# A change to a kernel

A Trainium2 kernel in Tile. Each change is traced through the code before it is run; then its result is given, and at the end why.

## The inputs

From the reference program:

~~~python
D_MODEL = 1024
BATCH = 1
SEQ = 256
DEPTH = 1
CHUNK = 64
Q_BLOCK = 128
RMS_EPS = 1e-6
ROPE_THETA = 10000.0
MAX_STREAM_OFFSET_CHUNKS = 512
DA_HEADS = 8
DA_HEAD_DIM = 64
DA_QK_WIDTH = DA_HEADS * 2 * DA_HEAD_DIM
DA_V_DIM = 2 * DA_HEAD_DIM
DA_V_WIDTH = DA_HEADS * DA_V_DIM
MLA_HEADS = 8
MLA_Q_RANK = 384
MLA_KV_RANK = 256
MLA_NOPE_DIM = 128
MLA_ROPE_DIM = 64
MLA_V_DIM = 128
MLA_QK_DIM = MLA_NOPE_DIM + MLA_ROPE_DIM
MLA_V_WIDTH = MLA_HEADS * MLA_V_DIM
IN_SPLITS = (DA_QK_WIDTH, DA_QK_WIDTH, DA_V_WIDTH, MLA_Q_RANK, MLA_KV_RANK, MLA_ROPE_DIM,
             D_MODEL, D_MODEL)
IN_COLS = sum(IN_SPLITS)
D_FF = ((8 * D_MODEL // 3 + 255) // 256) * 256
DEPTH_2 = 2
N_MIXERS = 2
N_RET_LAYERS = (DEPTH_2 + N_MIXERS - 1) // N_MIXERS
N_SB_LAYERS = DEPTH_2 // N_MIXERS
PLE_DIM = 256
D_FF_2 = 2816
FFN_RES_WEIGHT = 0.5
RET_HEADS = 4
RET_DK = D_MODEL // RET_HEADS
RET_QK = RET_HEADS * RET_DK
RET_DV = 2 * RET_DK
RET_V = RET_HEADS * RET_DV
RET_CHUNK = 128
def setup_inputs(seed=0):
    out = dict(first_inputs(seed))
    for name, value in second_inputs(seed + 1).items():
        if name != "x":
            out[name + "_2"] = value
    return out
def setup_inputs(seed=0):
    import zlib
    import numpy as np
    out = dict(_drawn_inputs(seed))
    spreads = {}
    factors = {'q_a_norm': 5.659,
     'kv_a_norm': 3.984,
     'lambda_q1': 2.746,
     'lambda_k1': 7.796,
     'lambda_q2': 8.0,
     'lambda_k2': 3.137,
     'da_subln': 4.724}
    for name, (base, spread) in spreads.items():
        noise = np.random.default_rng([zlib.crc32(name.encode()), seed]).standard_normal(out[name].shape)
        drawn = base * np.exp(spread * noise) if base else spread * noise
        out[name] = __import__('jax').numpy.asarray(drawn.astype(out[name].dtype))
    for name, factor in factors.items():
        out[name] = (out[name] * factor).astype(out[name].dtype)
    return out
~~~

## The kernel

This version passes the check below. Parts that the changes do not touch are left out, as marked.

~~~python
import math
from contextlib import ExitStack
import numpy as np
import concourse.bass as bass
import concourse.tile as tile
from concourse import mybir
from concourse._compat import with_exitstack
F32 = mybir.dt.float32
F32R = mybir.dt.float32r
I32 = mybir.dt.int32
AF = mybir.ActivationFunctionType
ALU = mybir.AluOpType
AX = mybir.AxisListType
PSUM = bass.MemoryType.PSUM
P = 128
T = 256
D = 1024
KT = D // P
# ... lines 19 to 22 left out
LAMBDA_INIT = 0.8 - 0.6 * math.exp(-0.3 * 0)
DA_SCALE = 64.0**-0.5
MLA_SCALE = 192.0**-0.5
SB_SCALE = 128.0**-0.5
MAGIC = 12582912.0
C1 = 6.28125
C2 = float(np.float32(math.floor((2 * math.pi - C1) * 2**20) / 2**20))
C3 = float(np.float32(2 * math.pi - C1 - C2))
PI_IN = 3.1415925
CHUNK = 2048
# ... lines 33 to 40 stand in the diff
FILL_STICK = (10, 10, 24)
TURN_AT = 3
WCOLS = 4204 * P
HIDDEN = ((0, 4), (4, 8), (8, 12), (12, 16), (16, 20), (20, 22))
R_MIX, R_FFN, R_G2 = 0, 1, 2
V_MIX_PRE, V_MIX_POST, V_FFN_PRE, V_FFN_POST = 0, 8, 16, 24
V_QA, V_KVA, V_SUBLN, V_GN, V_G2 = 32, 35, 37, 38, 54
NV = 54 + 2 * 8 * 8
K_ID, K_F1, K_F2, NK = 0, 128, 129, 130
K_TRI, K_M01, K_NEG, NKS = 0, 128, 256, 384
def constants():
# ... lines 52 to 56 left out
    for at in (192, 448):
        m[0, at : at + 64] = NEG
# ... lines 59 to 68 left out
    for h in range(4):
# ... lines 70 to 72 left out
        at = 256 * h
        d[:, at : at + P] = inner / 16.0
        d[:, at + P : at + 2 * P] = zeta[:, None] * xi[None, :] / 16.0
    return c, t, d, m
class Weights:
    def __init__(self):
        self.parts = []
    def __call__(self, at, n=P):
        for c0, c1, hi, lo in self.parts:
            if c0 <= at and at + n <= c1:
                return hi[:, at - c0 : at - c0 + n], lo[:, at - c0 : at - c0 + n]
        raise ValueError((at, n))
class Filler:
    def __init__(self):
        self.tasks, self.done = [], set()
    def add(self, key, task, when=lambda: True):
# ... lines 89 to 108 left out
    def until(self, key):
        while key not in self.done:
            assert self.step(), (key, [t[0] for t in self.tasks])
class Build:
    def __init__(self, ctx, tc, aps):
        self.ctx, self.tc, self.nc = ctx, tc, tc.nc
        self.aps = aps
        self.plan = []
        self.at = 0
# ... lines 118 to 123 left out
        self.sm = pool("sm", 2)
        self.tmp = pool("tmp", 2)
        self.psm = pool("psm", 4, space=PSUM)
        self.psa = pool("psa", 4, space=PSUM)
        self.filler, self.behind, self.late = Filler(), None, []
        self.later = None
    def chunk(self, blocks, each=None):
        nc = self.nc
        n = sum(len(cols) for _, _, _, cols in blocks)
        assert n <= CHUNK
        self.plan.append(blocks)
        r = self.raw.tile([P, CHUNK], F32, name="w_raw", tag="r")
        w = self.aps["w"][self.at : self.at + P * n].rearrange("(p n) -> p n", p=P)
        self.at += P * n
        if each is None:
            nc.sync.dma_start(r[:, :n], w)
        ends = np.cumsum([len(cols) for *_, cols in blocks]).tolist()
        pieces = -(-n // SUB)
        W, c0 = Weights(), 0
        for i in range(pieces):
            c1 = min(e for e in ends if e * pieces >= n * (i + 1))
            hi = self.hip.tile([P, SUB], F32R, name="w_hi", tag="a")
            lo = self.lop.tile([P, SUB], F32R, name="w_lo", tag="b")
            m = c1 - c0
            if each is not None:
                each(i)
                nc.sync.dma_start(r[:, c0:c1], w[:, c0:c1])
            nc.scalar.copy(hi[:, :m], r[:, c0:c1])
            nc.vector.tensor_sub(lo[:, :m], r[:, c0:c1], hi[:, :m].bitcast(F32))
            W.parts.append((c0, c1, hi, lo))
            c0 = c1
        return W
    def mm3(self, ps, w, x, start, stop):
        nc = self.nc
        mm = lambda a, b, **k: nc.tensor.matmul(ps, a, b, skip_group_check=True, **k)
        mm(w[0], x[0], start=start, stop=False)
        mm(w[0], x[1], start=False, stop=False)
        self.behind = mm(w[1], x[0], start=False, stop=stop).ins
    def mat(self, *a, **k):
        steps = self.mat_steps(*a, **k)
        while True:
            try:
                next(steps)
            except StopIteration as e:
                return e.value
    def mat_steps(self, specs, X, nk, each=None, then=None, avail=None):
        n = len(specs)
        mm = lambda *a, **k: self.nc.tensor.matmul(*a, skip_group_check=True, **k)
        ps = [self.main_ps() for _ in range(0, n, 2)]
        outs = [ps[i // 2][:, i % 2, :] for i in range(n)]
        steps = -(-nk * n * P // CHUNK)
        per = -(-nk // steps)
        for k0 in range(0, nk, per):
            ks = range(k0, min(nk, k0 + per))
            W = self.chunk([(name, lead, k, cols) for k in ks for name, lead, cols in specs], each)
            for k in ks:
                while avail is not None and avail() <= k:
                    yield 0
                hi, lo = X[0][:, k, :], X[1][:, k, :]
                w = [W(((k - k0) * n + i) * P) for i in range(n)]
                for i in range(n):
                    mm(outs[i], w[i][0], hi, start=k == 0 and i % 2 == 0, stop=False)
# ... lines 186 to 209 stand in the diff
        per = CHUNK // width
        for g in groups:
            at = {}
            for i in range(0, len(g), per):
                W = self.chunk([(name, lead, k, cols) for k in g[i : i + per] for name, lead, cols in parts])
                at.update({k: (W, x * width) for x, k in enumerate(g[i : i + per])})
            for b in range(2):
                if g is groups[0] and before[b] is not None:
                    before[b]()
                left = len(parts) * len(g)
                for j, (*_, cols) in enumerate(parts):
                    for k in g:
                        left -= 1
                        W, c = at[k]
                        x = tuple(t[:, k, b * P : (b + 1) * P] for t in X)
                        self.mm3(banks[b][j], x, W(c + starts[j], len(cols)), k == groups[0][0], k == groups[-1][-1])
                        if left == TURN_AT:
                            self.turn_at = self.behind
                yield b, g is groups[-1]
    def banks(self, pool, tag, n=512):
        return [[pool.tile([P, 512], F32, name="ps", tag=tag)[:, :n] for _ in range(2)] for _ in range(2)]
    def split(self, src, hi, lo, scale=None):
        nc = self.nc
        if scale is None:
            nc.scalar.copy(hi, src)
            nc.vector.tensor_sub(lo, src, hi.bitcast(F32))
        else:
            nc.scalar.activation(hi, src, AF.Copy, scale=scale)
            nc.vector.scalar_tensor_tensor(lo, src, scale, hi.bitcast(F32), op0=ALU.mult, op1=ALU.subtract)
    def sumsq(self, n, tile):
        nc = self.nc
        ss = self.psa.tile([P, 2], F32, name="ss", tag="a")
        acc = self.tmp.tile([P, T], F32, name="acc", tag="acc", bufs=1)
        for i in range(n):
            src = tile(i)
            sq = acc if i == 0 else self.tmp.tile([P, T], F32, name="sq", tag="sq")
            nc.scalar.activation(sq, src, AF.Square)
            if i:
                nc.gpsimd.tensor_add(acc, acc, sq)
            yield i, src
        for b in range(2):
            nc.tensor.matmul(
                ss[:, b : b + 1], acc[:, b * P : (b + 1) * P], self.ones[:, 0:1],
# ... lines 253 to 255 left out
    def power(self, v, n):
        r = self.sm.tile([P, n], F32, name="r", tag=f"r{n}", bufs=4)
        self.nc.gpsimd.tensor_tensor(r, v, self.mhalf[:, :n], op=ALU.pow)
        return r
    def rstd(self, n, scale=1.0):
        v = self.sm.tile([P, 2], F32, name="v", tag="v")
        self.nc.vector.tensor_scalar(v, self.ss, scale / n, EPS, op0=ALU.mult, op1=ALU.add)
        return self.power(v, 2)
    def bcast(self, r):
        nc = self.nc
        rb = self.psa.tile([P, T], F32, name="rb", tag="a")
        for b in range(2):
            nc.tensor.matmul(
                rb[:, b * P : (b + 1) * P], r[:, b : b + 1].to_broadcast([P, P]), self.ident, start=True, stop=True
            )
        return rb
    def bcast_sb(self, r, tag, out=None):
        rb = self.bcast(r)
        if out is None:
            out = self.sm.tile([P, T], F32, name="rbs", tag=tag, bufs=1)
        self.nc.scalar.copy(out, rb)
        return out
    def halves(self):
        return [self.act.tile([P, KT, T], F32R, name=f"x_{x}", tag=f"x{x}") for x in ("hi", "lo")]
    def prenorm(self, g):
        nc = self.nc
        hi, lo = self.halves()
        pieces = iter(range(KT))
        def each(_):
# ... lines 285 to 300 stand in the diff
                    nc.vector.tensor_scalar_mul(hi[:, k, :], pt[:, i, :], gk)
                else:
                    nc.scalar.activation(hi[:, k + i, :], pt[:, i, :], AF.Copy, scale=gk)
            for i in range(2):
                self.last = nc.vector.scalar_tensor_tensor(
# ... lines 306 to 311 stand in the diff
                self.norm(b, self.r, 1.0)
            yield
            with self.at_pe():
# ... lines 315 to 321 stand in the diff
        return self.power(v, 1)
    def end_tile(self, name, n):
        pool, tag = self.ends[name] if isinstance(self.ends, dict) else (self.ends, name)
        return pool.tile([P, n], F32, name=name, tag=tag)
    def square(self, src, out, scale):
        sq = self.tmp.tile([P, 512], F32, name="sq", tag="sq")
        self.nc.scalar.activation(sq, src, AF.Square, scale=scale, accum_out=out)
    def residual(self, b, srcs, gains, c, scale):
        nc = self.nc
        with self.urgent():
            s = self.sm.tile([P, 2], F32, name="s2", tag="s2")
            og = self.end_tile("og", D).rearrange("p (j n) -> p j n", j=2)
            for j, src in enumerate(srcs):
                self.square(src, s[:, j : j + 1], math.sqrt(c / D) / scale)
                if j:
                    r = self.rms(s, c)
                nc.vector.tensor_mul(og[:, j, :], src, gains[:, j * 512 : (j + 1) * 512])
            if scale != 1.0:
                r1, r = r, self.sm.tile([P, 1], F32, name="r1", tag="r1s")
                nc.vector.tensor_scalar_mul(r, r1, 1.0 / scale)
            for j in range(2):
                h = self.h[:, b, j * 512 : (j + 1) * 512]
                nc.vector.scalar_tensor_tensor(h, og[:, j, :], r, h, op0=ALU.mult, op1=ALU.add)
    def features(self, b, X, g, R, c):
        nc = self.nc
        with self.urgent():
            tiles = []
            for j in range(2):
                pt = self.psa.tile([P, 4, P], F32, name="xt", tag="a")
                with self.tc.issue_after(self.turn_at):
                    for i in range(4):
                        k = 4 * j + i
                        nc.tensor.transpose(pt[:, i, :], self.h[:, b, k * P : (k + 1) * P], self.ident)
                tiles += [(4 * j + i, pt[:, i, :]) for i in range(4)]
            half = lambda x, k: X[x][:, k, b * P : (b + 1) * P]
            for k, t in tiles:
                a = nc.scalar.activation(half(0, k), t, AF.Copy, scale=g[:, k : k + 1])
            for k, t in tiles:
                v = nc.vector.scalar_tensor_tensor(
                    half(1, k), t, g[:, k : k + 1], half(0, k).bitcast(F32), op0=ALU.mult, op1=ALU.subtract
                )
        self.late.append(lambda: self.behind_tiles(a.ins, v.ins, lambda: self.norm(b, R, c)))
# ... lines 364 to 377 left out
    def next_stage(self, g, c=1.0):
        X = self.halves()
        R = self.sm.tile([P, 2], F32, name="R", tag="R")
        return X, R, [lambda b=b: self.features(b, X, g, R, c) for b in range(2)]
    def gain_row(self, i):
        t = self.end_tile("gr", D)
        self.nc.gpsimd.dma_start(t, self.aps["rows"][i : i + 1, :].to_broadcast([P, D]))
        return t
    def end_stage(self, name, lead, Y, nk, row, c=1.0, first=None, pend=()):
        gains = self.gain_row(row)
        half = lambda j: (name, lead, range(j * 512, (j + 1) * 512))
        if first is None:
            parts, tail = [half(0), half(1)], 4
            banks = self.banks(self.psm, "m")
        else:
            parts, tail = [half(1)], 8
            new = [self.main_ps() for _ in range(2)]
            banks = [[t.rearrange("p a t -> p (a t)")] for t in new]
        per = CHUNK // (512 * len(parts))
        ks = list(range(nk))
        groups = [ks[i : min(i + per, nk - tail)] for i in range(0, nk - tail, per)] + [ks[nk - tail :]]
        pend = list(pend)
        for b, done in self.tokens(parts, Y, nk, banks, groups):
            while pend:
                pend.pop(0)()
            if done:
                self.residual(b, [first[b], banks[b][0]] if first else banks[b], gains, c, 1.0)
    def vec(self, at, n):
        return self.vecs[:, at : at + n]
    def scaled(self, at, n, c):
        t = self.const.tile([P, n], F32, name=f"g{at}", tag=f"g{at}")
        self.nc.vector.tensor_scalar_mul(t, self.vec(at, n), c)
        return t
    def setup(self):
        nc, const, aps = self.nc, self.const, self.aps
        self.h = self.act.tile([P, 2, D], F32, name="h", tag="h")
        self.h0 = self.h.rearrange("p b d -> p (b d)").rearrange("p (k t) -> p k t", k=KT)
        self.vecs = const.tile([P, NV], F32, name="vecs")
        self.kc = const.tile([P, NK], F32, name="kc")
        nc.scalar.dma_start(self.kc[:, :P], aps["kc"][:, :P])
        nc.scalar.dma_start(self.vecs[:, :KT], aps["vecs"][:, :KT])
        self.pos = self.tmp.tile([P, T], I32, name="pos", tag="s")
        self.lam = self.tmp.tile([P, 4 * 64], F32, name="lam", tag="s")
# ... lines 421 to 431 stand in the diff
        nc.sync.dma_start(self.pos, aps["pos1"].to_broadcast([P, T]))
        nc.sync.dma_start(self.vecs[:, KT:], aps["vecs"][:, KT:])
        nc.sync.dma_start(self.lam, aps["lam"].to_broadcast([P, 4 * 64]))
    def setup_more(self):
        nc, const, aps = self.nc, self.const, self.aps
        mk = self.tmp.tile([1, 4 * P], F32, name="mk", tag="sq")
        nc.gpsimd.dma_start(mk, aps["mk"])
        masks = self.rounded(const, "masks", mk)
        self.q0, self.k1 = masks[:, 0:P], masks[:, P:]
        self.cos1, self.sin1 = self.rope_table("1", self.pos, self.kc[:, K_F1 : K_F1 + 1], const)
        lt = self.lam
        pr = self.tmp.tile([P, 2, 64], F32, name="pr", tag="a")
        l4 = lt.rearrange("p (a b) -> p a b", a=4)
        nc.vector.tensor_mul(pr, l4[:, 0:2, :], l4[:, 2:4, :])
        sm = self.sm.tile([P, 2], F32, name="lsum", tag="v")
        nc.vector.tensor_reduce(sm, pr, axis=AX.X, op=ALU.add)
        le = self.sm.tile([P, 2], F32, name="lexp", tag="v")
        with self.tc.issue_after(self.last_sin):
            nc.scalar.activation(le, sm, AF.Exp)
        self.nlam = const.tile([P, 1], F32, name="nlam")
        nc.vector.tensor_sub(self.nlam, le[:, 1:2], le[:, 0:1])
        nc.vector.tensor_scalar_add(self.nlam, self.nlam, -LAMBDA_INIT)
    def rounded(self, pool, name, src):
        t = pool.tile(list(src.shape), F32R, name=name)
        self.nc.vector.tensor_copy(t, src)
        return t
    def rope_table(self, n, pos, freq, pool):
        nc, tmp = self.nc, self.tmp
        V = nc.vector
        t = lambda tag: tmp.tile([P, T], F32, name=f"t{tag}", tag=tag)
        ang, q = t("a"), t("t")
        V.tensor_scalar_mul(ang, pos, freq)
        V.tensor_scalar(q, ang, 1.0 / (2 * math.pi), MAGIC, op0=ALU.mult, op1=ALU.add)
        V.tensor_scalar_add(q, q, -MAGIC)
        for c in (C1, C2, C3):
            V.scalar_tensor_tensor(ang, q, -c, ang, op0=ALU.mult, op1=ALU.add)
        m = t("t")
        V.scalar_tensor_tensor(m, ang, -1.0, ang, op0=ALU.mult, op1=ALU.max)
        V.tensor_scalar(m, m, -1.0, math.pi / 2, op0=ALU.mult, op1=ALU.add)
# ... lines 471 to 486 left out
    def rope(self, ps, cs, out, stack=False):
        nc = self.nc
        c, s = cs
        wide = lambda a: a[:, None, :].to_broadcast([P, 2, T])
        t1 = self.ph.tile([P, 2, T], F32, name="t1", tag="ra")
        t2 = self.ph.tile([P, 2, T], F32, name="t2", tag="rb")
# ... lines 493 to 504 left out
    def main_ps(self):
        return self.psm.tile([P, 2, T], F32, name="ps", tag="m")
    def ffn(self, X, R, before, names, lead, row, c):
        nc = self.nc
        gate, up, down = names
        A = [self.big.tile([P, FF, T], F32R, name=f"a_{x}", tag=f"a{x}") for x in ("hi", "lo")]
        pend = []
        def hidden(m0, m1, b, banks):
# ... lines 513 to 517 left out
            def turned():
                pt = self.psa.tile([P, 4, P], F32, name="at", tag="a")[:, : m1 - m0, :]
                for i in range(m1 - m0):
                    nc.tensor.transpose(pt[:, i, :], a[:, i * P : (i + 1) * P], self.ident)
                self.split(pt, *[t[:, m0:m1, b * P : (b + 1) * P] for t in A])
            pend.append(turned)
        for m0, m1 in HIDDEN:
# ... lines 525 to 527 left out
            per = 4 if m0 == 0 or n < 512 else 2
# ... lines 529 to 535 left out
        with self.tc.tile_pool(name="ends", bufs=1) as self.ends:
            self.end_stage(down, lead, A, FF, row, c, pend=pend)
    def scores(self, Ss, parts):
        mm = self.nc.tensor.matmul
        with self.at_pe():
            for S in Ss:
                mm(S, self.q0, self.k1, start=True, stop=False, skip_group_check=True)
            for b in range(2):
                at = slice(0, P) if b == 0 else slice(P, 3 * P)
# ... lines 545 to 549 left out
    def softmax(self, Ss, scale):
        nc = self.nc
        n = len(Ss)
        cols = (slice(0, P), slice(P, 3 * P))
# ... lines 554 to 561 left out
        for e, S in enumerate(Ss):
            for b in range(2):
                i = slice(2 * e + b, 2 * e + b + 1)
                nc.scalar.activation(
                    p[:, e, cols[b]], S[:, cols[b]], AF.Exp, bias=nm[:, i], scale=scale, accum_out=sums[:, i]
                )
        rs = self.sm.tile([P, 4], F32, name="rs", tag="rs")
        nc.vector.reciprocal(rs[:, : 2 * n], sums[:, : 2 * n])
        return p, rs
    def transposed(self, p):
        nc = self.nc
        pt = self.psa.tile([P, 3 * P], F32, name="pt", tag="a")
        with self.at_pe():
            for b in range(3):
                nc.tensor.transpose(pt[:, b * P : (b + 1) * P], p[:, b * P : (b + 1) * P], self.ident)
        out = self.ph.tile([P, 3 * P], F32, name="pts", tag="pts", bufs=2)
        nc.scalar.copy(out, pt)
        return out
    def values(self, v, p):
        mm = self.nc.tensor.matmul
        o = self.psa.tile([P, T], F32, name="o", tag="a")
        with self.at_pe():
# ... lines 584 to 586 left out
    def token_steps(self, name, lead, X, nk, cols, avail=None):
        ps = [self.main_ps().rearrange("p a t -> p (a t)") for _ in range(2)]
        for k0 in range(0, nk, 4):
            ks = range(k0, min(nk, k0 + 4))
            W = self.chunk([(name, lead, k, cols) for k in ks])
            for j, k in enumerate(ks):
                while avail is not None and avail() <= k:
                    yield 0
                for b in range(2):
                    x = tuple(t[:, k, b * P : (b + 1) * P] for t in X)
                    self.mm3(ps[b], x, W(j * 512, 512), k == 0, k == nk - 1)
                yield 12
        return ps
    def urgent(self):
        return self.tc.high_priority(100)
    def at_pe(self):
        return self.tc.issue_after(self.behind)
    def values_out(self, v, c, r, pss):
        for b, ps in enumerate(pss):
# ... lines 606 to 636 stand in the diff
        cr1 = self.rope_scaled(self.cos1, self.sin1, rbs, mix, "1")
        kr = tile("kr")
        def latent(at, n, gv, tag):
            hi, lo = [tile(f"{tag}_{x}", dt=F32R, n=n) for x in "hl"]
            def part(k):
                self.split(zt[:, at + k, :], hi[:, k, :], lo[:, k, :], self.vec(gv + k, 1))
                return zt[:, at + k, :]
            for _ in self.sumsq(n, part):
                pass
            return (hi, lo), self.rstd(n * P)
        oa = [tile(f"oa_{x}", dt=F32R, n=KT) for x in "hl"]
        va = mix.tile([P, 2, D], F32, name="va", tag="va")
        gsub = self.scaled(V_SUBLN, 1, 1.0 - LAMBDA_INIT)
        F = self.filler = Filler()
        proj, S, T_, V = {}, {}, {}, {}
        count = {"S": 0, "V": 0, "O": 0}
# ... lines 653 to 663 stand in the diff
            proj[j] = tile("q", "q", 2), tile("k", "k", 2)
            for x in range(2):
                self.rope(ps[x], cr1, proj[j][x], True)
        def da_scores(h):
            q, k = proj[h // 2]
            Ss = [self.psa.tile([P, 3 * P], F32, name="S", tag="a") for _ in range(2)]
            row = lambda t, e: t[64 * e : 64 * e + 64, h % 2, :]
            self.scores(Ss, [[(row(q, e), row(k, e))] for e in range(2)])
            p, rs = self.softmax(Ss, DA_SCALE)
            nc.vector.tensor_scalar_mul(rs[:, 2:4], rs[:, 2:4], self.nlam)
            for b, c in enumerate((slice(0, P), slice(P, 3 * P))):
                nc.vector.tensor_scalar_mul(p[:, 0, c], p[:, 0, c], rs[:, b : b + 1])
                nc.vector.scalar_tensor_tensor(
                    p[:, 0, c], p[:, 1, c], rs[:, 2 + b : 3 + b], p[:, 0, c], op0=ALU.mult, op1=ALU.add
                )
            return p
        def da_out(h, pt):
            o = self.psa.tile([P, 2, P], F32, name="o", tag="a")
            v = va[:, :, h * P : (h + 1) * P]
            with self.at_pe():
                for b, i, j in ((0, 0, 0), (1, 1, 0), (1, 2, 1)):
                    nc.tensor.matmul(o[:, b, :], pt[:, i * P : (i + 1) * P], v[:, j, :], start=j == 0, stop=j == b)
            oo = self.ph.tile([P, 2, P], F32, name="oo", tag="oo", bufs=2)
            v = self.sm.tile([P, 2], F32, name="vs", tag="vs")
            for b in range(2):
                sq = self.ph.tile([P, P], F32, name="sq2", tag="sq2", bufs=2)
                nc.scalar.activation(sq, o[:, b, :], AF.Square, accum_out=v[:, b : b + 1])
            v2 = self.sm.tile([P, 2], F32, name="v2", tag="v2")
            nc.vector.tensor_scalar(v2, v, 1.0 / P, EPS, op0=ALU.mult, op1=ALU.add)
# ... lines 693 to 696 left out
        def da_features(h, oo):
            pt = self.psa.tile([P, T], F32, name="ot", tag="a")
            with self.at_pe():
                for b in range(2):
                    nc.tensor.transpose(pt[:, b * P : (b + 1) * P], oo[:, b, :], self.ident)
            self.split(pt, oa[0][:, h, :], oa[1][:, h, :], gsub)
        vb = mix.tile([P, 2, D], F32, name="vb", tag="vb")
        ob, qr = [], {}
        def mla_key():
            cols = [("w_in", (0,), [c0 + i % 32 for i in range(P)]) for c0 in (3712, 3744)]
            self.rope((yield from self.mat_steps(cols, X, KT))[0], cr1, kr, True)
        def mla_rope(t):
            half = lambda o: ("w_uq", (0,), [(4 * t + h) * 192 + 128 + o + i for h in order for i in range(32)])
            ps = (yield from self.mat_steps([half(0), half(32)], CQ, 3))[0]
            qr[t] = tile("qr", f"qr{t}")
            self.rope(ps, crq, qr[t], True)
        def mla_values(c):
            cols = [(4 * c + h) * 256 + 128 + i for h in range(4) for i in range(P)]
            self.values_out(vb, c, rkv, (yield from self.token_steps("w_ukv", (0,), CKV, 2, cols)))
        def mla_proj(j):
            out = []
            for name, width, nk, XX, rr, tag in (("w_uq", 192, 3, CQ, rq, "q"), ("w_ukv", 256, 2, CKV, rkvb, "k")):
                cols = [range(h * width, h * width + P) for h in (2 * j, 2 * j + 1)]
                ps = (yield from self.mat_steps([(name, (0,), c) for c in cols], XX, nk))[0]
                out.append(tile(tag, tag, 2))
                nc.vector.tensor_mul(out[-1], ps, wide(rr, 2))
            proj[4 + j] = out
        def mla_scores(h):
            q, k = proj[4 + h // 2]
            i, base = h % 4 // 2, 64 * (h % 2)
            Ss = [self.psa.tile([P, 3 * P], F32, name="S", tag="a")]
            rows = slice(base, base + 64)
            self.scores(Ss, [[(q[:, h % 2, :], k[:, h % 2, :]), (qr[h // 4][rows, i, :], kr[rows, i, :])]])
            p, rs = self.softmax(Ss, MLA_SCALE)
            for b, c in enumerate((slice(0, P), slice(P, 3 * P))):
                nc.vector.tensor_scalar_mul(p[:, 0, c], p[:, 0, c], rs[:, b : b + 1])
            return p
        def mla_out(h, pt):
            if not ob:
# ... lines 736 to 753 stand in the diff
        F.add("p1", da_proj(1))
        F.add("va1", da_values(1))
        CQ, rq = latent(0, 3, V_QA, "cq")
        F.fill(FILL_LATENTS[0])
        CKV, rkv = latent(3, 2, V_KVA, "ckv")
        F.fill(FILL_LATENTS[1])
# ... lines 760 to 766 stand in the diff
        F.add("p3", da_proj(3), pair(3))
        F.add("r0", mla_rope(0), pair(3))
        F.add("p4", mla_proj(0), pair(4))
        F.add("vb0", mla_values(0), pair(4))
        F.add("r1", mla_rope(1), pair(5))
        F.add("p5", mla_proj(1), pair(5))
# ... lines 773 to 781 stand in the diff
            F.until(f"p{h // 2}")
            if h >= 8:
                F.until("kr")
                F.until(f"r{(h - 8) // 4}")
            with self.urgent():
                S[h] = da_scores(h) if h < 8 else mla_scores(h - 8)
            count["S"] += 1
        scores(0)
        for h in range(16):
            a, b, c = FILL_DA if h < 8 else FILL_MLA
            F.fill(a)
            if 0 < h <= 8:
                with self.urgent():
                    da_features(h - 1, V[h - 1])
                count["O"] += 1
            if h < 15:
                scores(h + 1)
            F.fill(b)
            with self.urgent():
                pt = self.transposed(S[h][:, 0, :])
            F.fill(c)
            if h < 8:
                F.until(f"va{h // 4}")
                with self.urgent():
# ... lines 806 to 825 stand in the diff
            u = [up.tile([P, 16, T], F32R, name=f"u_{x}") for x in "hl"]
            with tc.tile_pool(name="ret", bufs=1) as rt:
                self.ph = rt
                first = self.ret_heads(rt, X, R, before, u)
            with tc.tile_pool(name="ends", bufs=1) as self.ends:
                self.end_stage("ret_w_out_2", (0,), u, 16, row, first=first)
    def first_half(self, name, Y, nk, avail):
        return (yield from self.token_steps(name, (0,), Y, nk, range(512), avail))
    def ret_heads(self, rt, X, R, before, u):
        nc = self.nc
        spec = lambda c0: ("ret_w_in_2", (0,), range(c0, c0 + P))
        F = self.filler = Filler()
        qk, v, sg, s, on = {}, {}, {}, {}, {}
        count = {"T": 0}
        def turned(h, ps):
            qk[h] = [rt.tile([P, 2, T], F32, name=x, tag=x, bufs=2) for x in "qk"]
            for x in range(2):
                self.rope(ps[x], turn, qk[h][x])
        def proj(h):
            cols = [spec(base + h * 256 + o) for base in (0, 1024) for o in (0, P)]
            turned(h, (yield from self.mat_steps(cols, X, KT)))
        def vcols(h):
            return range(2048 + h * 512, 2048 + (h + 1) * 512)
        def values(h):
            values_out(h, (yield from self.token_steps("ret_w_in_2", (0,), X, KT, vcols(h))))
        def values_out(h, ps):
            v[h] = [rt.tile([P, 2, 512], F32R, name=f"v_{x}", tag=f"v_{x}", bufs=2) for x in "hl"]
            for b, p in enumerate(ps):
                self.split(p, v[h][0][:, b, :], v[h][1][:, b, :], R[:, b : b + 1])
        def gate(h):
            cols = range(4096 + h * 512, 4096 + (h + 1) * 512)
            ps = yield from self.token_steps("ret_w_in_2", (0,), X, KT, cols)
            sg[h] = rt.tile([P, 2, 512], F32, name="sg", tag="sg")
            for b in range(2):
                nc.scalar.activation(sg[h][:, b, :], ps[b], AF.Silu, scale=R[:, b : b + 1])
# ... lines 861 to 863 left out
        first = []
        def out_first():
            first.extend((yield from self.first_half("ret_w_out_2", u, 16, lambda: count["T"])))
        def scores(h):
            q, k = qk[h]
            S = self.psa.tile([P, 3 * P], F32, name="S", tag="a")
# ... lines 870 to 882 left out
        def outputs(h):
# ... lines 884 to 886 left out
            behind = self.behind
# ... lines 888 to 905 left out
        def features(h, i):
            pt = self.psa.tile([P, T], F32, name="ot", tag="a")
# ... lines 908 to 915 left out
        for _ in self.tokens(parts, X, KT, [[p] for p in v0], groups, before):
            self.settle()
        ps = self.mat([spec(base + o) for base in (0, 1024) for o in (0, P)], X, KT)
        values_out(0, v0)
        self.rbs = self.bcast_sb(R, "rbs")
# ... lines 921 to 945 left out
    def stick(self, X, R, before, row):
        nc, tc = self.nc, self.tc
        spec = lambda c0: ("sb_w_in_2", (0,), range(c0, c0 + P))
        with tc.tile_pool(name="stick", bufs=1) as sp:
# ... lines 950 to 962 left out
            qk, z, count = {}, {}, {"V": 0}
# ... lines 964 to 966 left out
            first = []
# ... lines 968 to 973 left out
            def scores(h):
                q = qk[h]
                S = self.psa.tile([P, W3], F32, name="S", tag="a")
# ... lines 977 to 1019 left out
            self.rbs = self.bcast_sb(R, "rbs")
# ... lines 1021 to 1040 left out
            with tc.tile_pool(name="ends", bufs=1) as self.ends:
                self.end_stage("sb_w_out_2", (0,), oT, KT, row, first=first)
    def embed_in(self, i):
        pt = self.tmp.tile([P, SUB], F32, name="pt", tag="sq")
        self.nc.gpsimd.dma_start(pt, self.aps["pT"][:, i * 2 * T : (i + 1) * 2 * T])
        self.split(pt, *self.pe)
    def embed(self, i, e):
        nc = self.nc
        hi, lo = [t.rearrange("p (k t) -> p k t", k=2) for t in self.pe]
        parts = [("ple_w_proj_2", (i,), range(j * 512, (j + 1) * 512)) for j in range(2)]
        banks = self.banks(self.psa, "a")
        for b, _ in self.tokens(parts, (hi, lo), 2, banks, [[0, 1]]):
            for j in range(2):
                nc.scalar.copy(e[:, b, j * 512 : (j + 1) * 512], banks[b][j])
    def ple(self, i, X, R, before, e, row, out=None):
        with self.tc.tile_pool(name="ends", bufs=1) as self.ends:
            self.ple_gate(i, X, R, before, e, row, out)
    def ple_gate(self, i, X, R, before, e, row, out):
# ... lines 1059 to 1063 left out
        for b, done in self.tokens(parts, X, KT, banks, groups, before):
# ... lines 1065 to 1076 left out
            if out is not None:
                for j in range(2):
                    at = slice(j * 512, (j + 1) * 512)
                    nc.sync.dma_start(out[:, b, at], self.h[:, b, at])
    def run(self):
# ... lines 1082 to 1095 left out
        for i in range(2):
# ... lines 1097 to 1099 left out
            mixer = self.stick if i else self.retention
# ... lines 1101 to 1113 left out
def laid_out(plan, inputs):
    flat = np.empty(WCOLS * P, np.float32)
    at = 0
# ... lines 1117 to 1120 left out
        for name, lead, k, cols in blocks:
# ... lines 1122 to 1130 left out
def kernel(**inputs):
# ... lines 1132 to 1154 left out
    aps = {
        k: nc.dram_tensor(f"in_{k}", v.shape, mybir.dt.from_np(v.dtype), kind="ExternalInput").ap()
        for k, v in arrays.items()
    }
    aps["w"] = nc.dram_tensor("in_w", (WCOLS * P,), F32, kind="ExternalInput").ap()
    aps["out"] = nc.dram_tensor("out_0", (P, KT * T), F32, kind="ExternalOutput").ap()
# ... lines 1161 to 1166 left out
~~~

## The check

Each version is built for the chip and then run in the instruction-level simulator with its race detector on. The run must end, and the outputs must be finite and agree with the reference within bounds. A version can fail by a data race, a semaphore race, a deadlock, NaN or inf, wrong values, a read of memory that it has not written, or a refusal by the build. The simulator fills memory that was never written with NaN and refuses most reads of bytes that still belong to an earlier tile. Tile gives a tile its slot at its first write; tiles of one tag take their slots in the order in which the code first writes them, while other ready work may be reordered; a deadlock over slots is found when the kernel is built. The race detector takes semaphore waits and drains, with what follows from them, as order. Queue order serves between TensorE's matmuls and transposes, except in the row-tile case below; on another engine it does not order a compute instruction's write after an earlier compute instruction's read, whatever the distance. It also counts as data races, when nothing orders them, two engines on one PSUM bank and 32-partition quadrant, reads included; two matmuls from different row tiles of one tiling mode into one bank and quadrant; and two Pool instructions in which different Q7 cores both read or both write the same 16 partitions, the cores being counted from each operand's start partition. A wait on an engine's compute instruction covers its earlier compute instructions. Most reads of SBUF or PSUM bytes last written under another tensor's name are refused, padding included.

## Change 1, to the kernel above

~~~diff
--- before.py
+++ after.py
@@ -33,8 +33,8 @@
 SUB = 512
 WB = 12
 REST_AT = 7
-WARM = 8
-NORM_AT = {1: (2, 4), 4: (7,)}
+WARM = (8, 5)
+X_AT = (0, 2, 3, 5)
 FILL_LATENTS = (24, 28)
 FILL_DA, FILL_MLA = (30, 48, 26), (8, 10, 10)
 FILL_RET = (30, 40)
@@ -186,24 +186,10 @@
                     mm(outs[i], w[i][1], hi, start=False, stop=False)
                 for i in range(n):
                     self.behind = mm(outs[i], w[i][0], lo, start=False, stop=k == nk - 1).ins
-                if then is not None and k in NORM_AT[n]:
-                    next(then, None)
+                if then is not None:
+                    then(k)
                 yield 3 * n
         return ps
-    def columns(self, name, X, nk, first):
-        spec = lambda m: (name, (0,), range(m * P, (m + 1) * P))
-        for m in range(4):
-            yield m, first[m // 2][:, m % 2, :]
-        per = max(1, CHUNK // (nk * P))
-        for m in range(4, KT):
-            i = (m - 4) % per
-            if i == 0:
-                W = self.chunk([(*spec(x)[:2], k, spec(x)[2]) for x in range(m, m + per) for k in range(nk)])
-            ps = self.main_ps()[:, 0, :]
-            for k in range(nk):
-                x = (X[0][:, k, :], X[1][:, k, :])
-                self.mm3(ps, W((i * nk + k) * P), x, k == 0, k == nk - 1)
-            yield m, ps
     def tokens(self, parts, X, nk, banks, groups, before=(None, None)):
         width = sum(len(cols) for *_, cols in parts)
         starts = np.cumsum([0] + [len(cols) for *_, cols in parts]).tolist()
@@ -285,16 +271,21 @@
             i = next(pieces)
             if i == REST_AT:
                 self.loads()
-            if i >= KT // 2:
-                return
-            k = 2 * i
-            at = slice(k * P, (k + 2) * P)
-            nc.sync.dma_start(self.h[:, :, at], self.aps["x"].rearrange("p (b d) -> p b d", b=2)[:, :, at])
+            if i in X_AT:
+                k = 2 * X_AT.index(i)
+                at = slice(k * P, (k + 2) * P)
+                nc.sync.dma_start(self.h[:, :, at], self.aps["x"].rearrange("p (b d) -> p b d", b=2)[:, :, at])
+                if i == 0:
+                    turned(0)
+        def turned(k):
             pt = self.psa.tile([P, 2, T], F32, name="xt", tag="a")
             for i in range(2):
                 for b in range(2):
                     src = self.h[:, b, (k + i) * P : (k + i + 1) * P]
-                    nc.tensor.transpose(pt[:, i, b * P : (b + 1) * P], src, self.ident)
+                    self.behind = nc.tensor.transpose(pt[:, i, b * P : (b + 1) * P], src, self.ident).ins
+            if k == 0:
+                with self.at_pe():
+                    self.dummies(WARM[1])
             for i in range(2):
                 gk = g[:, k + i : k + i + 1]
                 if k + i == 0:
@@ -306,6 +297,10 @@
                     lo[:, k + i, :], pt[:, i, :], g[:, k + i : k + i + 1], hi[:, k + i, :].bitcast(F32),
                     op0=ALU.mult, op1=ALU.subtract,
                 ).ins
+        def behind(k):
+            if k % 2 == 0 and k + 2 < KT:
+                with self.at_pe(), self.urgent():
+                    turned(k + 2)
         def rest():
             self.r = self.sm.tile([P, 2], F32, name="R", tag="R")
             for b in range(2):
@@ -315,7 +310,7 @@
                 rb = self.bcast(self.r)
             self.rbs = self.sm.tile([P, T], F32, name="rbs", tag="rbs", bufs=1)
             nc.scalar.copy(self.rbs, rb)
-        return (hi, lo), rest(), each
+        return (hi, lo), rest(), each, behind
     def rms(self, sums, c):
         v = self.sm.tile([P, 1], F32, name="v1", tag="v1")
         self.nc.vector.tensor_scalar(v, sums[:, 0:1], sums[:, 1:2], c * EPS, op0=ALU.add, op1=ALU.add)
@@ -421,11 +416,13 @@
         self.ident = self.kc[:, K_ID : K_ID + P]
         self.ones = const.tile([P, P], F32, name="ones")
         nc.vector.memset(self.ones, 1.0)
-        dummy = self.psa.tile([P, P], F32, name="dummy", tag="a")
-        for _ in range(WARM):
-            nc.tensor.matmul(dummy, self.ones, self.ones, start=True, stop=True)
+        self.dummies(WARM[0])
         self.mhalf = const.tile([P, 2], F32, name="mhalf")
         nc.vector.memset(self.mhalf, -0.5)
+    def dummies(self, n):
+        dummy = self.psa.tile([P, P], F32, name="dummy", tag="a")
+        for _ in range(n):
+            self.nc.tensor.matmul(dummy, self.ones, self.ones, start=True, stop=True)
     def loads(self):
         nc, aps = self.nc, self.aps
         nc.sync.dma_start(self.kc[:, P:], aps["kc"][:, P:])
@@ -606,31 +603,33 @@
             self.nc.vector.tensor_scalar_mul(v[:, b, c * 512 : (c + 1) * 512], ps, r[:, b : b + 1])
     def first(self):
         nc, tc = self.nc, self.tc
-        X, rest, each = self.prenorm(self.vec(V_MIX_PRE, 8))
+        X, rest, *opening = self.prenorm(self.vec(V_MIX_PRE, 8))
         with tc.tile_pool(name="mix", bufs=1) as mix:
             self.ph = mix
-            merged = self.mixer(mix, X, rest, each)
-            self.ends = {"og": (mix, "oa_h"), "gr": (mix, "ta")}
-            self.end_stage("w_o", (0,), merged, KT, R_MIX)
+            merged, pend = self.mixer(mix, X, rest, *opening)
+            self.ends = {"og": (mix, "oa_h"), "gr": (mix, "oa_l")}
+            self.end_stage("w_o", (0,), merged, KT, R_MIX, pend=pend)
         return self.next_stage(self.vec(V_FFN_PRE, 8))
-    def mixer(self, mix, X, rest, each):
+    def mixer(self, mix, X, rest, each, behind):
         nc = self.nc
         w_in = lambda c0: ("w_in", (0,), range(c0, c0 + P))
         wide = lambda a, n: a[:, None, :].to_broadcast([P, n, T])
         order = (0, 2, 1, 3)
         tile = lambda name, tag=None, bufs=None, dt=F32, n=2: mix.tile([P, n, T], dt, name=name, tag=tag or name, bufs=bufs)
-        ta, tb = tile("ta", n=KT), self.h0
-        zt = tb
-        z4 = self.mat([w_in(3072 + i * P) for i in range(4)], X, KT, each=each)
-        def then():
-            after = self.last
-            next(rest)
-            yield
-            next(rest, None)
-            with self.tc.issue_after(after):
-                self.setup_more()
-        (z5,) = self.mat([w_in(3072 + 4 * P)], X, KT, then=then())
+        zt = self.h0
+        ta, tb = mix.tile([P, 2, D], F32, name="ta", tag="ta"), self.h
+        z4 = self.mat([w_in(3072 + i * P) for i in range(4)], X, KT, each=each, then=behind)
+        def then(k):
+            if k == 2:
+                next(rest)
+            elif k == 4:
+                next(rest, None)
+                with self.tc.issue_after(self.last):
+                    self.setup_more()
+        (z5,) = self.mat([w_in(3072 + 4 * P)], X, KT, then=then)
         r, rbs = self.r, self.rbs
+        rh = self.sm.tile([P, 2], F32, name="rh", tag="rh", bufs=1)
+        nc.vector.tensor_scalar_mul(rh, r, 0.5)
         for i in range(2):
             nc.vector.tensor_mul(zt[:, 2 * i : 2 * i + 2, :], z4[i], wide(rbs, 2))
         nc.vector.tensor_mul(zt[:, 4, :], z5[:, 0, :], rbs)
@@ -653,11 +652,10 @@
         def da_values(c):
             cols = range(2048 + c * 512, 2048 + (c + 1) * 512)
             self.values_out(va, c, r, (yield from self.token_steps("w_in", (0,), X, KT, cols)))
-        def gates(dst, c0, m):
-            ps = (yield from self.mat_steps([w_in(c0 + i * P) for i in (m, m + 1)], X, KT))[0]
-            z = self.tmp.tile([P, 2, T], F32, name="z", tag="gu")
-            nc.vector.tensor_mul(z, ps, wide(rbs, 2))
-            nc.scalar.activation(dst[:, m : m + 2, :], z, AF.Tanh, scale=0.5)
+        def gates(dst, c0, c):
+            cols = range(c0 + c * 512, c0 + (c + 1) * 512)
+            for b, ps in enumerate((yield from self.token_steps("w_in", (0,), X, KT, cols))):
+                nc.scalar.activation(dst[:, b, c * 512 : (c + 1) * 512], ps, AF.Tanh, scale=rh[:, b : b + 1])
         def da_proj(j):
             half = lambda base, o: ("w_in", (0,), [base + (4 * j + s) * 64 + o + i for s in order for i in range(32)])
             ps = yield from self.mat_steps([half(base, o) for base in (0, 1024) for o in (0, 32)], X, KT)
@@ -736,18 +734,16 @@
                 ob[:] = [self.act.tile([P, KT, T], F32R, name=f"ob_{x}", tag=f"x{x}") for x in ("hi", "lo")]
             o = self.values(vb[:, :, h * P : (h + 1) * P], pt)
             self.split(o, ob[0][:, h, :], ob[1][:, h, :])
-        def proj_a(m):
-            cols = [("w_proj_a", (0,), range(x * P, (x + 1) * P)) for x in range(m, m + 4)]
-            ps = yield from self.mat_steps(cols, oa, KT)
-            for x in range(2):
-                g = ta[:, m + 2 * x : m + 2 * x + 2, :]
-                nc.vector.scalar_tensor_tensor(g, g, 1.0, ps[x], op0=ALU.add, op1=ALU.mult)
+        def proj_a(c):
+            cols = range(c * 512, (c + 1) * 512)
+            for b, ps in enumerate((yield from self.token_steps("w_proj_a", (0,), oa, KT, cols))):
+                g = ta[:, b, c * 512 : (c + 1) * 512]
+                nc.vector.scalar_tensor_tensor(g, g, 1.0, ps, op0=ALU.add, op1=ALU.mult)
         first_b = []
         def proj_b():
             while not ob:
                 yield 0
-            cols = [("w_proj_b", (0,), range(x * P, (x + 1) * P)) for x in range(4)]
-            first_b.extend((yield from self.mat_steps(cols, ob, KT, avail=lambda: count["V"] - 8)))
+            first_b.extend((yield from self.first_half("w_proj_b", ob, KT, lambda: count["V"] - 8)))
         F.add("p0", da_proj(0))
         F.add("va0", da_values(0))
         F.until("va0")
@@ -760,7 +756,7 @@
         rq = self.bcast_sb(rq, "cq")
         rkvb = self.bcast_sb(rkv, "ckv")
         crq = self.rope_scaled(self.cos1, self.sin1, rq, mix, "q")
-        g = iter([gates(d, c0, m) for d, c0 in ((ta, 3776), (tb, 4800)) for m in range(0, KT, 2)])
+        g = iter([gates(d, c0, m) for d, c0 in ((ta, 3776), (tb, 4800)) for m in range(2)])
         pair = lambda j: lambda: count["S"] >= 2 * (j - 1)
         F.add("p2", da_proj(2), pair(2))
         F.add("kr", mla_key())
@@ -773,9 +769,9 @@
         F.add("vb1", mla_values(1), pair(5))
         F.add("p6", mla_proj(2), pair(6))
         F.add("p7", mla_proj(3), pair(7))
-        for i in range(8):
+        for i in range(4):
             F.add(f"g{i}", next(g))
-        for m in (0, 4):
+        for m in range(2):
             F.add("pa", proj_a(m), lambda: count["O"] == 8)
         F.add("pb", proj_b())
         def scores(h):
@@ -806,20 +802,35 @@
                     V[h] = da_out(h, pt)
             else:
                 F.until(f"vb{(h - 8) // 4}")
-                F.until("g7")
+                F.until("g3")
                 with self.urgent():
                     mla_out(h - 8, pt)
             count["V"] += 1
         F.until("pb")
         mhi, mlo = [mix.tile([P, KT, T], F32R, name=f"m_{x}", tag=t) for x, t in (("h", "va"), ("l", "vb"))]
-        for m, ps in self.columns("w_proj_b", ob, KT, first_b):
-            t = self.tmp.tile([P, T], F32, name="t", tag="t")
-            nc.vector.scalar_tensor_tensor(t, tb[:, m, :], 1.0, ps, op0=ALU.add, op1=ALU.mult)
-            t2 = self.tmp.tile([P, T], F32, name="mt", tag="a")
-            nc.vector.tensor_add(t2, t, ta[:, m, :])
-            self.split(t2, mhi[:, m, :], mlo[:, m, :], 0.5)
+        def merged(c, pss):
+            for b, ps in enumerate(pss):
+                a, z = [t[:, b, c * 512 : (c + 1) * 512] for t in (ta, tb)]
+                nc.vector.scalar_tensor_tensor(z, z, 1.0, ps, op0=ALU.add, op1=ALU.mult)
+                nc.vector.tensor_add(a, a, z)
+        def turned(c, b):
+            pt = self.psa.tile([P, 4, P], F32, name="mt", tag="a")
+            for i in range(4):
+                nc.tensor.transpose(pt[:, i, :], ta[:, b, (4 * c + i) * P : (4 * c + i + 1) * P], self.ident)
+            self.split(pt, *[t[:, 4 * c : 4 * c + 4, b * P : (b + 1) * P] for t in (mhi, mlo)], 0.5)
+        merged(0, first_b)
+        pend = [lambda c=c, b=b: turned(c, b) for c in range(2) for b in range(2)]
+        steps = self.token_steps("w_proj_b", (0,), ob, KT, range(512, D))
+        while True:
+            try:
+                next(steps)
+            except StopIteration as stop:
+                merged(1, stop.value)
+                break
+            if len(pend) > 2:
+                pend.pop(0)()
         nc.gpsimd.dma_start(self.h, self.aps["x"].rearrange("p (b d) -> p b d", b=2))
-        return mhi, mlo
+        return (mhi, mlo), pend
     def retention(self, X, R, before, row):
         tc = self.tc
         with tc.tile_pool(name="ret_u", bufs=1) as up:
~~~

### Trace

1. Hunks in order.
- Constants: `WARM = (8, 5)`, `X_AT`; `NORM_AT` goes.
- `mat_steps`: `then` becomes a callback `then(k)`; `columns` is removed.
- `prenorm`: x loads are keyed by `X_AT`; transposes move to `turned(k)` (psa tag "a"), called from `each(0)` and from `behind(k)`; five more dummy matmuls.
- `setup`: the dummy loop becomes `dummies(n)`.
- `first`/`mixer`: `ta` is token-major `[P, 2, D]`, `tb` is `self.h`, `zt` is `self.h0`; new `rh`; "gr" moves from slot "ta" to "oa_l".
- `gates`, `proj_a`, `proj_b`: from `mat_steps` to `token_steps`; eight gate tasks become four, "g7" becomes "g3".
- Tail: `merged`, `turned`, and a `pend` list handed to `end_stage`.

2. How many times is `each` called, and are x columns loaded before their transposes? For z4, n=4 and nk=8: `steps` = 8·4·128/2048 = 2, `per` = 4. Each chunk has 2048 columns, so `pieces` is 4, one per k. That gives calls 0..7, so `next(pieces)` over eight items does not run out. The loads are: call 0 gives columns of k=0,1; call 2 gives 2,3; call 3 gives 4,5; call 5 gives 6,7; call 7 runs `self.loads()`. The first chunk traces calls 0..3 before any matmul. `turned(2)` comes after k=0, and `turned(4)` after k=2, both after their loads. `turned(6)` comes after k=4, which lies behind the second chunk's calls 4..7. All h bytes are written before being read.

3. Is X written before the matmuls read it? k=0,1 come from `turned(0)` in `each(0)`. k=2,3 come from `turned(2)` after k=0, k=4,5 after k=2, k=6,7 after k=4. The guard `k + 2 < KT` stops at k=6. Every `X[..][:, k, :]` is written earlier in the trace, so Tile gives true dependencies.

4. Could the ordering edges form a cycle? `self.at_pe()` in `behind` takes the last matmul of k. The new transposes follow it, and that matmul depends only on earlier X. The dummies follow the transposes of `turned(0)`. Nothing earlier depends on something later. psa "a" has 4 slots, first written as dummy, xt0, dummy, xt2, xt4 (reusing the first), xt6 (reusing a released one). xt0 is released by its hi and lo operations, which need only `g` and the transposes. The second dummy has no reader, like the first one, and is released by its writers. No slot is awaited by its own holder.

5. PSUM state: each transpose goes to its own psa bank, `[P,2,T]` fp32 = 2 KiB. A zero region is bank × quadrant, as the Trainium skill's PSUM page states, so the open z4 groups in psm banks keep their bits. Within the xt bank, PE, ACT and DVE accesses lie in one tile and are serialized by bank.

6. `then` for z5: k=2 runs `next(rest)`, so the norms read all of h after every load; k=4 runs the broadcast and `setup_more` behind `self.last`. The second `next` takes a default, so the generator's end raises nothing. The printed lines set `self.last` only in `turned`, so taking it at k=4 instead of k=2 names the same instruction. `zt` overwrites h only after the norms in trace order.

7. Does `tb = self.h` clobber `zt`? The five zt slices cover flat elements 0..1279 of the same tile. Gates g2 and g3 write it, but they are added after both `latent` calls, whose splits and squares read zt. It is one tensor seen through a rearranged view, so overlaps are tracked and no foreign name arises.

8. Gate values: `token_steps` returns two `[P, 512]` banks, tokens on partitions. `scale=rh[:, b : b + 1]` is r/2 for that token block, the same r indexing as `values_out`. tanh(0.5·r·z) equals the former value. Columns 3776..4799 and 4800..5823 end exactly at `IN_COLS` = 5824. `rh` is one `[P,2]` tile, written from r by VectorE before any gate reads it.

9. Weight totals: four gates × 8 k × 512, proj_a 2 × 8 × 512 and proj_b 2 × 8 × 512 equal the old column counts, so `WCOLS` holds. Chunks stay 2048 wide with 512 pieces, and `W(j * 512, 512)` falls inside one piece.

10. psm "m" pressure: gates now hold two banks rather than one. While `proj_b` waits with two banks, another two-bank task fits in 4. `F.until("g3")` comes before `ob` takes X's slots, so all gate reads of X precede it. The filler's body is left out; costs per task family are unchanged (4·8·12 = 8·8·6 = 384).

11. Tail. `first_b` holds half 0 and `merged(0)` forms z=(z+1)·ps, a=a+z: one PSUM input, legal for VectorE. `steps` yields eight times; the first two pop `turned(0,0)` and `turned(0,1)`, reading `ta` half 0, already final. Then `merged(1)` runs, and two lambdas remain. The 0.5 sits in `split`, giving 0.5·((1+ta)·A+(1+tb)·B) as before.

12. Is m read unwritten in `end_stage`? tail is 4, per is 2, groups are [0,1], [2,3], [4..7]. Groups 0 and 1 read k 0..3, written by the two popped turns for both b. The first yield, after group 0 with b=0, pops everything left, writing k 4..7. The last group reads them later.

13. Slots there: "gr" must be first written at the start of `end_stage`, while `ta` is still read by the pending turns. In slot "ta" that would have been a wait behind later work; the diff puts it in "oa_l", whose readers are `proj_a`, finished earlier. `[P, D]` fp32 is 4 KiB in an 8 KiB slot. The reload of `self.h` is traced after `merged(1)` has read tb, and before `residual`. The pending turns read only `ta`, which no later tile takes in the printed lines.

14. Forecast: no fault is found. The riskiest access is the last group's read of m tiles 4..7, closed by `while pend:` after the first yield, together with "gr" moving to "oa_l". What remains open is the hidden filler and the value returned by `transpose(...)`, whose `.ins` is now taken. The version should pass.

Verdict before the run: it passes the check (chance of passing: 84 in 100).

### Result

The version passed the check.

## Why change 1 passed

A near version produced NaN or inf:

~~~text
NonfiniteError: xt_193 has 32768 nan elements, 100%
~~~

From that version to this one:

~~~diff
--- before.py
+++ after.py
@@ -35,4 +35,5 @@
 REST_AT = 7
 WARM = (8, 5)
+X_AT = (0, 2, 3, 5)
 FILL_LATENTS = (24, 28)
 FILL_DA, FILL_MLA = (30, 48, 26), (8, 10, 10)
@@ -271,6 +272,7 @@
             if i == REST_AT:
                 self.loads()
-            if i % 2 == 0:
-                at = slice(i * P, (i + 2) * P)
+            if i in X_AT:
+                k = 2 * X_AT.index(i)
+                at = slice(k * P, (k + 2) * P)
                 nc.sync.dma_start(self.h[:, :, at], self.aps["x"].rearrange("p (b d) -> p b d", b=2)[:, :, at])
                 if i == 0:
~~~

The easiest place to break was x reaching `self.h` before the transposes read it. For z4, `steps` is 2 and `per` is 4, so the first chunk traces `each` calls 0 to 3, then runs k 0 to 3. `behind` calls `turned(4)` after k=2, before calls 4 to 7 are traced. Columns 4 and 5 must therefore be loaded by call 3, and `X_AT = (0, 2, 3, 5)` does that.

The near version's `if i % 2 == 0:` loaded them in call 4, after `turned(4)` in program order. Its transposes read bytes of `self.h` never written, which the simulator fills with NaN. `xt_193` is likely that tile: 32768 is 128 × 256, one `pt[:, i, :]` of `[P, 2, T]`, wholly NaN. `turned(2)` and `turned(6)` had their loads in either version.

The deciding rule comes from the code and the checker's NaN fill: Tile's dependencies follow the order in which the code issues accesses, so a later load cannot feed an earlier read. What stale SBUF would give on a chip is not run.

The trace in hindsight. Step 2 decided it: it placed each load by call number and each `turned` by k, and found columns 4 and 5 loaded in call 3, before `turned(4)`. The near run breaks exactly there.

One phrase in step 2 is false: the first chunk traces calls 0..3 "before any matmul". Call 0 runs `turned(0)`, whose `self.dummies(WARM[1])` issues five matmuls before calls 1 to 3; it is z4's own matmuls that follow all four calls. The load order stands. Step 5 is also wrong to say that "each transpose goes to its own psa bank": the four transposes of one `turned` call share the bank of one `pt`, and it is each call that has its own. Nothing accumulates there, and the z4 groups lie in psm banks, not in that one, so the conclusion about the z4 groups stands.

Step 14 ranked the m tiles 4..7 riskiest, while the run shows the x loads were the tighter place. Step 10 rested partly on the hidden filler. The pass settles, for the simulator, the filler and `.ins` on `transpose(...)`.

To carry over. When a change hangs loads on one callback and their readers on another, number both in issue order, chunk by chunk, and check that every load is issued before its first reader.
